# A change to a kernel

A Trainium2 kernel in raw Bass. Each change is traced through the code before it is run; then its result is given, and at the end why.

## The inputs

From the reference program:

~~~python
D_MODEL = 1024
BATCH = 1
SEQ = 512
DEPTH = 2
MEM_LEN = 256
D_FF = 2816
FFN_RES = 0.5
EPS = 1e-6
MIX_W = D_MODEL
CONV_W = D_MODEL // 4
CONV_LEN = 3
HG_HEAD_DIM = 64
HG_W = 3 * D_MODEL // 8
HG_HEADS = HG_W // HG_HEAD_DIM
HG_EXP_CLIP = 80.0
RW_HEAD_DIM = 64
RW_W = MIX_W - CONV_W - HG_W
RW_HEADS = RW_W // RW_HEAD_DIM
RW_DECAY_RANK = 64
RW_A_RANK = 64
RW_G_RANK = 128
RW_PROJ = 3 * RW_W + RW_DECAY_RANK + RW_A_RANK + RW_G_RANK
RW_SPLITS = (RW_W, 2 * RW_W, 3 * RW_W, 3 * RW_W + RW_DECAY_RANK, 3 * RW_W + RW_DECAY_RANK + RW_A_RANK)
RW_DECAY_SCALE = 0.606531
RW_GN_EPS = 64e-5
CONV_PROJ = 3 * CONV_W
HG_PROJ = 4 * HG_W
IN_W = CONV_PROJ + HG_PROJ + RW_PROJ
CHUNK = 64
XA_HEADS = 4
XA_HEAD_DIM = D_MODEL // XA_HEADS
DEPTH_2 = 1
A_HEADS = 4
A_QK_DIM = 64
A_V_DIM = 2 * A_QK_DIM
B_HEADS = 4
B_HEAD_DIM = 64
DILATED_PATTERNS = ((128, 1), (512, 4), (2048, 16))
DILATED_BLK = 128
C_HEADS = 4
C_HEAD_DIM = 64
IDX_HEADS = 8
IDX_DIM = 64
TOPK_MAX = 256
def setup_inputs(seed=0):
    out = dict(first_inputs(seed))
    for name, value in second_inputs(seed + 1).items():
        if name != "x":
            out[name + "_2"] = value
    return out
def setup_inputs(seed=0):
    import zlib
    import numpy as np
    out = dict(_drawn_inputs(seed))
    spreads = {}
    factors = {'conv_b': 3.071,
     'hgrn_lb_logits': 6.726,
     'hgrn_norm': 4.168,
     'rwkv_k_k': 6.96,
     'rwkv_ln_w': 4.694,
     'xattn_norm': 8.0,
     'mem_norm': 7.561,
     'ffn2_norm': 3.686,
     'lam_q1_2': 5.905,
     'lam_k1_2': 5.002,
     'norm_mem_2': 5.256,
     'norm_memkv_2': 3.691,
     'conv_b_2': 11.724,
     'lam_q2_2': 3.824,
     'lam_k2_2': 3.001}
    for name, (base, spread) in spreads.items():
        noise = np.random.default_rng([zlib.crc32(name.encode()), seed]).standard_normal(out[name].shape)
        drawn = base * np.exp(spread * noise) if base else spread * noise
        out[name] = jnp.asarray(drawn.astype(out[name].dtype))
    for name, factor in factors.items():
        out[name] = (out[name] * factor).astype(out[name].dtype)
    return out
~~~

## The kernel

This version passes the check below. Parts that the changes do not touch are left out, as marked.

~~~python
from contextlib import ExitStack, contextmanager
import math
import numpy as np
import concourse.bass as bass
from concourse import mybir
F32 = mybir.dt.float32
F32R = mybir.dt.float32r
I32 = mybir.dt.int32
ALU = mybir.AluOpType
ACT = mybir.ActivationFunctionType
AX = mybir.AxisListType
P = 128
D = 1024
S = 512
# ... lines 15 to 19 left out
C = 64
NCH = S // C
# ... lines 22 to 34 left out
U3 = 3 * S
# ... lines 36 to 90 left out
def stage(nc, *signals):
    with ExitStack() as held:
        sems = [held.enter_context(nc.semaphore(name)) for name in signals]
        with nc.Block(no_gpsimd_drain=True) as block:
            yield (block, *sems)
        first, last = min(s.num for s in sems), max(s.num for s in sems)
        nc.all_engine_barrier(sems_to_clear=range(first, last + 1))
def chain(engine, sem):
    count = [0]
    def link(instruction):
        instruction.then_inc(sem, 1)
        count[0] += 1
        engine.wait_ge(sem, count[0])
    return link
# ... lines 105 to 109 left out
        at = (nc.sbuf_base + 31) // 32 * 32
# ... lines 111 to 116 left out
        self.spare = sb("spare", [P, 2 * KD * S], at)
# ... lines 118 to 155 left out
        self.ps = held.enter_context(nc.psum_tensor("ps", [P, 8, 512], F32))
# ... lines 157 to 159 left out
    def c(self, name):
        return self.const[:, CONST[name][0]:CONST[name][0] + CONST[name][1]]
    def v1(self, name, k):
        at = self.layer * NV1 + VEC1[name][0] + k
# ... lines 164 to 175 left out
def rms_norm(core, src, gain, n_tok=S, dst=None, parts=None):
# ... lines 177 to 180 left out
    with stage(nc, "squared", "summed", "rooted", "inverted", "scaled", "upper", "lower") as (
            block, squared, summed, rooted, inverted, scaled, upper, lower):
        @block.scalar
        def _(act):
            for k in range(KD):
                act.activation(sq[:, k * n_tok:(k + 1) * n_tok], src(k), ACT.Square).then_inc(squared, 1)
            act.wait_ge(summed, 1)
            act.activation(root, core.ps[:, 0, 0:n_tok], ACT.Sqrt, bias=core.eps(), scale=1.0 / D).then_inc(rooted, 1)
            if parts:
                for k in range(KD):
                    act.wait_ge(scaled, k + 1)
                    act.activation(parts[0][:, k, :], whole[:, k, :], ACT.Copy).then_inc(upper, 1)
        @block.tensor
        def _(pe):
            for k in range(KD):
                pe.wait_ge(squared, k + 1)
                last = pe.matmul(core.ps[:, 0, 0:n_tok], core.c("ones"), sq[:, k * n_tok:(k + 1) * n_tok],
                                 start=(k == 0), stop=(k == KD - 1))
            last.then_inc(summed, 1)
        @block.vector
        def _(dve):
# ... lines 202 to 204 left out
            for k in range(KD):
                to = whole[:, k, :] if parts else dst(k)
# ... lines 207 to 214 left out
        self.core, self.halved, self.parted, self.used = core, halved, parted, used
# ... lines 216 to 221 left out
        core, total = self.core, len(self.plan)
# ... lines 223 to 229 left out
        core.ahead = []
        for j, block in enumerate(then):
# ... lines 232 to 236 left out
        core, j, width = self.core, n % RING, self.plan[n][2]
# ... lines 238 to 242 left out
        core, j, width = self.core, n % RING, self.plan[n][2]
# ... lines 244 to 247 left out
        core, j = self.core, n % RING
# ... lines 249 to 274 left out
        self.core, self.sems = core, dict(zip(names, sems))
# ... lines 276 to 291 left out
        ph, core = self.phase, self.phase.core
# ... lines 293 to 297 left out
        ph, core = self.phase, self.phase.core
# ... lines 299 to 308 left out
        ph, core = self.phase, self.phase.core
# ... lines 310 to 312 left out
        ph, core = self.phase, self.phase.core
# ... lines 314 to 316 left out
        ph, core = self.phase, self.phase.core
# ... lines 318 to 330 left out
        ph, core = self.phase, self.phase.core
# ... lines 332 to 335 left out
        ph, core = self.phase, self.phase.core
# ... lines 337 to 345 left out
        ph, core = self.phase, self.phase.core
# ... lines 347 to 349 left out
        ph, core = self.phase, self.phase.core
# ... lines 351 to 356 left out
        ph, core = self.phase, self.phase.core
# ... lines 358 to 360 left out
        ph, core = self.phase, self.phase.core
        act.wait_ge(ph["step"], 2)
        act.activation(core.total2, core.total2, ACT.Sqrt, bias=core.eps(),
                       scale=1.0 / D).then_inc(ph["rooted2"], 1)
# ... lines 365 to 369 left out
        ph, core = self.phase, self.phase.core
# ... lines 371 to 374 left out
        dve.tensor_tensor(core.total2, core.ps[:, 6, :], core.total[:, :], ALU.mult).then_inc(ph["step"], 1)
        dve.wait_ge(ph["step"], 1)
        dve.tensor_tensor(core.total2, core.total2, core.total[:, :], ALU.mult).then_inc(ph["step"], 1)
    def vector_root2(self, dve):
        ph, core = self.phase, self.phase.core
# ... lines 380 to 385 left out
        core = self.phase.core
# ... lines 387 to 403 left out
        self.phase, self.core, self.blocks, self.banks, self.norm = phase, phase.core, its_blocks, banks, norm
# ... lines 405 to 460 left out
        ph, core, p = self.phase, self.core, self.base + i // 2
        self.done(dve, i)
        ps = core.ps[:, self.bank(i), :]
# ... lines 464 to 475 left out
class ConvGated(Part):
    def __init__(self, phase, its_blocks, norm, x, first_half):
# ... lines 478 to 484 left out
        spare = self.core.spare
# ... lines 486 to 520 left out
    def taps(self, dve, i):
        ph, n = self.phase, self.base + i
        raw, to = self.raw[:, n % 4, :], self.conv[:, n % 4, :]
# ... lines 524 to 533 left out
        ph, core, k = self.phase, self.core, p - self.base // 2
# ... lines 535 to 538 left out
        ph, core, n = self.phase, self.core, self.base + i
# ... lines 540 to 576 left out
        ph, core = self.phase, self.core
# ... lines 578 to 586 left out
    def __init__(self, phase, its_blocks, banks, norm, x, dst, n_tok=S, source=None, first_banks=None):
        super().__init__(phase, its_blocks, banks, norm)
        self.x, self.dst, self.n_tok, self.source, self.first_banks = x, dst, n_tok, source, first_banks
# ... lines 590 to 611 left out
    def __init__(self, phase, its_blocks, x, tok_tiles, dst, bank_of, first_banks=None, columns=None):
        super().__init__(phase, its_blocks, ())
        self.columns = columns
        self.x, self.tok_tiles, self.dst, self.bank_of, self.first_banks = x, tok_tiles, dst, bank_of, first_banks
        self.base = phase.take("copied", 2 * tok_tiles)
    def tensor_all(self, pe):
        ph, core = self.phase, self.core
# ... lines 619 to 643 left out
class MixIn(Project):
    def __init__(self, phase, io, layer, norm, first_banks):
        core = phase.core
# ... lines 647 to 652 left out
        self.lb, self.keep, self.dec = core.small[:, 0:3], core.small[:, 3:6], core.small[:, 32:56]
# ... lines 654 to 665 left out
        ph, core = self.phase, self.core
# ... lines 667 to 684 left out
        link = chain(act, self.phase["step_a"])
# ... lines 686 to 689 left out
        ph, core = self.phase, self.core
# ... lines 691 to 733 left out
        link = chain(dve, self.phase["step_v"])
# ... lines 735 to 748 left out
    def vector_aside(self, dve, i, link):
        ph, core, p = self.phase, self.core, self.core.big
        three = lambda a: a.rearrange("p (m t) -> p m t", m=3)
# ... lines 752 to 842 left out
        self.phase, self.core, self.dram, self.gain = phase, phase.core, dram, gain
# ... lines 844 to 890 left out
        self.phase, self.core, self.q, self.mk, self.mv, self.parts = phase, phase.core, q, mk, mv, parts
# ... lines 892 to 898 left out
        ph, core, ps = self.phase, self.core, self.core.ps
# ... lines 900 to 932 left out
        ph, ps = self.phase, self.core.ps
# ... lines 934 to 959 left out
        ph, ps = self.phase, self.core.ps
# ... lines 961 to 985 left out
        self.phase, self.core = phase, phase.core
# ... lines 987 to 1002 left out
class Swiglu:
    def __init__(self, phase, w_in, w_out, layer, norm, x, scale, then, gate=Gated):
        n_in = 2 * HALF
        core = phase.core
# ... lines 1007 to 1009 left out
        at = phase.given["hidden"]
        given = lambda n: lambda pe: lambda k: pe.wait_ge(phase["hidden"], at + n * HALF + k + 1)
        self.parts = []
        for n in range(2):
            self.parts.append(gate(phase, ins[n], norm, x, n == 0))
            base = phase.given["added"]
            before = (lambda pe, i, base=base: pe.wait_ge(phase["added"], base - 2 + i)) if n else None
# ... lines 1017 to 1029 left out
        core, big = phase.core, phase.core.big
        self.phase, self.core = phase, core
# ... lines 1032 to 1091 left out
def to_token_major(core, moves):
    ps = core.ps
    n_moves = len(moves)
    with stage(core.nc, "turned", "copied_a", "copied_v") as (block, turned, copied_a, copied_v):
        @block.tensor
        def _(pe):
            for n, (src, _) in enumerate(moves):
                for q in range(4):
                    if n >= 2:
                        pe.wait_ge(copied_v if n % 2 else copied_a, 4 * (n // 2 - 1) + q + 1)
                    for m in range(3):
                        last = pe.transpose(ps[:, 4 * (n % 2) + q, m * P:(m + 1) * P], src(m, q),
                                            core.c("ident"))
                    last.then_inc(turned, 1)
        @block.scalar
        def _(act):
            for n in range(0, n_moves, 2):
                for q in range(4):
                    act.wait_ge(turned, 4 * n + q + 1)
                    act.activation(moves[n][1][:, q, :], ps[:, q, 0:384], ACT.Copy).then_inc(copied_a, 1)
        @block.vector
        def _(dve):
            for n in range(1, n_moves, 2):
                for q in range(4):
                    dve.wait_ge(turned, 4 * n + q + 1)
                    dve.tensor_copy(moves[n][1][:, q, :], ps[:, 4 + q, 0:384]).then_inc(copied_v, 1)
def half(h):
    return slice(C * h, C * h + C)
CORNERS = ((0, 0), (1, 1), (0, 1), (1, 0))
SYSTEMS = [(m, h, 2 * q + r) for m in range(3) for q in range(NCH // 2) for h, r in CORNERS]
def by_head(ps, base, m, h, c, n=1):
# ... lines 1123 to 1125 left out
def hgrn(core, g2, layer):
    nc, ps, big = core.nc, core.ps, core.big
    u = [core.scr[:, n, :] for n in range(9)]
    three = lambda a: a.rearrange("p (m t) -> p m t", m=3)
    q, k, v, g = (big[:, n:n + 3, :] for n in (HQ, HF, HI, HG))
    b, ke, qe = u[0], u[3], u[4]
    v_n, ke_n = (u[n].rearrange("p (q f) -> p q f", q=4) for n in (6, 7))
    att = u[8]
    dec = core.small[:, 32:56]
    to_token_major(core, [(tokens_of(v), v_n), (tokens_of(three(ke)), ke_n)])
    gap = [u[1], u[2], u[3]]
    with stage(nc, "step", "gapped", "grown", "formed", "scored", "picked", "moved", "lora_g") as (
            block, step, gapped, grown, formed, scored, picked, moved, lora_g):
        @block.sync
        def _(sp):
            sp.dma_start(core.scr[:, 5, 512:512 + 384], g2[layer]).then_inc(lora_g, 16)
            sp.wait_ge(lora_g, 16)
# ... lines 1143 to 1180 left out
        def _(act):
            act.activation(core.y[:, 0:2, :], big[:, 0:2, :], ACT.Copy).then_inc(moved, 1)
            for n in range(len(LEVELS)):
                act.wait_ge(gapped, 2 * (n + 1))
                act.activation(gap[n % 3], gap[n % 3], ACT.Exp).then_inc(grown, 1)
# ... lines 1186 to 1199 left out
    kv = u[3].rearrange("p (c f) -> p c f", c=NCH)
    state = core.spare[:, 0:9 * 192].rearrange("p (c f) -> p c f", c=9)
    sq, roots = three(u[0]), core.small[:, 64:88]
    with stage(nc, "inside", "added", "taken", "copied", "step", "carried", "crossed", "summed_v", "squared", "meant",
# ... lines 1204 to 1207 left out
        def _(pe):
            chunk_updates(pe, ps, added, ke_n, v_n)
            for m in range(3):
                if m == 2:
                    pe.wait_ge(taken, 2)
# ... lines 1213 to 1215 left out
            pe.wait_ge(taken, 4)
            for m in range(3):
                if m:
                    pe.wait_ge(copied, m)
                state_outputs(pe, ps, crossed, state, lambda m, h, c: three(qe)[half(h), m, c * C:(c + 1) * C], 2, [m])
            pe.wait_ge(copied, 3)
# ... lines 1222 to 1228 left out
        def _(act):
            act.wait_ge(added, 1)
            take_updates(act, ps, kv, taken)
            for m in range(3):
                act.wait_ge(inside, m + 1)
                copy_by_parity(act, ps, m, o, copied, 4)
            for m in range(3):
                act.wait_ge(summed_v, 2 * (m + 1))
# ... lines 1237 to 1240 left out
        def _(dve):
            link = chain(dve, step)
            link(dve.memset(state[:, 0, :], 0.0))
            dve.wait_ge(taken, 4)
            dv = dec.rearrange("p (m c) -> p m c", m=3)
# ... lines 1246 to 1251 left out
            for m in range(3):
                dve.wait_ge(crossed, m + 1)
                dve.wait_ge(copied, m + 1)
                for h in range(2):
                    dve.tensor_tensor(o[half(h), m, :], o[half(h), m, :], ps[half(h), (2 * m + h + 2) % 8, :],
                                      ALU.add).then_inc(summed_v, 1)
            dve.wait_ge(summed_v, 6)
# ... lines 1259 to 1270 left out
        at = (4 * m + q) * 2
        last = pe.matmul(core.ps[:, bank, at:at + 2], squares[:, q * P:(q + 1) * P], core.c("pair")[:, 0:P:C],
                         start=True, stop=True)
    return last
def spread_to_heads(pe, core, bank, m, roots):
    for q in range(4):
        for h in range(2):
            at = (4 * m + q) * 2 + h
            last = pe.matmul(core.ps[half(h), bank, q * P:(q + 1) * P], roots[:, at:at + 1].to_broadcast([P, C]),
                             core.c("ident"), start=True, stop=True)
    return last
def att_of(att, m, h, c):
    at = ((h * 4 + c // 2) * 3 + m) * C
    return att[half(c % 2), at:at + C]
def chunk_outputs(pe, ps, done, terms, base=0, tiles=range(3)):
    for m in tiles:
        for q in range(NCH // 2):
            for h, r in CORNERS:
                (lhs, rhs), = terms(m, h, 2 * q + r)
                last = pe.matmul(ps[half(h), (base + 2 * m + r) % 8, q * C:(q + 1) * C], lhs, rhs, start=True, stop=True)
        last.then_inc(done, 1)
def copy_by_parity(act, ps, m, o, taken, base=0):
    dst = o[:, m, :].rearrange("p (q r t) -> p r q t", r=2, t=C)
    bank = (base + 2 * m) % 8
    act.activation(dst, ps[:, bank:bank + 2, 0:256].rearrange("p r (q t) -> p r q t", t=C), ACT.Copy).then_inc(taken, 1)
def chunk_updates(pe, ps, done, left, right):
    for m in range(3):
        for q in range(NCH // 2):
            for h, r in CORNERS:
                at = slice((2 * m + h) * C, (2 * m + h + 1) * C)
                last = pe.matmul(ps[half(h), 2 * r + q // 2, q % 2 * 192 + m * C:q % 2 * 192 + (m + 1) * C],
                                 left[half(r), q, at], right[half(r), q, at], start=True, stop=True)
    last.then_inc(done, 1)
def take_updates(act, ps, kv, taken):
    dst = kv.rearrange("p (b q r) f -> p b q r f", b=2, r=2)
    for bank in range(4):
        r, b = divmod(bank, 2)
        act.activation(dst[:, b, :, r, :], ps[:, bank, 0:384].rearrange("p (q f) -> p q f", q=2),
                       ACT.Copy).then_inc(taken, 1)
def state_outputs(pe, ps, done, state, q, base, tiles):
    for m in tiles:
        for c in range(NCH):
            for h in range(2):
                last = pe.matmul(ps[half(h), (base + 2 * m + h) % 8, c * C:(c + 1) * C], state[half(h), c, m * C:(m + 1) * C],
                                 q(m, h, c), start=True, stop=True)
        last.then_inc(done, 1)
def by_parity(ps, m, h, c):
# ... lines 1318 to 1325 stand in the diff
    a = [flat(big[:, 3 * n:3 * n + 3, :]) for n in range(9)]
    spare = core.spare
    three = lambda x: x.rearrange("p (m t) -> p m t", m=3)
    r, k, v = a[6], a[7], a[8]
    lora_w, lora_g = core.scr[:, 5, 0:384], core.scr[:, 5, 512:512 + 384]
    log_w, gate_a, cum_w, kk = flat(big[:, 2:5, :]), s[4], s[6], s[7]
    g, bonus = a[0], a[1]
    ar = flat(big[:, 6:12, :]).rearrange("p (w m c t) -> p w m c t", w=2, m=3, c=NCH)
    a_flat = a[2]
    b_hat, k_hat = a[4], a[5]
    dec = core.small[:, 32:56]
    chunks = lambda x: x.rearrange("p (m c t) -> p m c t", m=3, c=NCH)
    roots = core.small[:, 64:88]
    with stage(nc, "step", "squared", "summed", "rooted", "inverted", "spread", "rated", "bonus_sum", "shifted",
               "grown", "low_rank", "opened", "cum") as (
            block, step, squared, summed, rooted, inverted, spread, rated, bonus_sum, shifted, grown, low_rank, opened, cum):
        norm, prod, e_in, e_out, e_prev = s[0], s[1], s[2], s[3], s[8]
        @block.vector
        def _(dve):
            link = chain(dve, step)
            for m in range(3):
                dve.tensor_tensor_scan(three(cum_w)[:, m], core.c("runs"), three(log_w)[:, m], 0.0, ALU.mult,
# ... lines 1348 to 1350 left out
            for m in range(3):
                link(dve.tensor_scalar(three(kk)[:, m], three(k)[:, m], core.v1("k_k", m), None, ALU.mult))
            dve.tensor_tensor(norm, kk, kk, ALU.mult).then_inc(squared, 1)
            dve.wait_ge(opened, 3)
            for m in range(3):
                link(dve.tensor_scalar(three(prod)[:, m], three(gate_a)[:, m], -1.0, core.v1("k_a", m), ALU.add, ALU.mult))
            link(dve.scalar_tensor_tensor(k, prod, 1.0, k, ALU.add, ALU.mult))
            for m in range(3):
                last = dve.scalar_tensor_tensor(three(prod)[:, m], three(r)[:, m], core.v1("r_k", m), three(k)[:, m],
# ... lines 1360 to 1402 left out
        def _(act):
            for m in range(3):
                act.wait_ge(low_rank, m + 1)
                act.activation(three(gate_a)[:, m], ps[:, m, :], ACT.Sigmoid, bias=core.v1("a0", m)).then_inc(opened, 1)
            act.wait_ge(shifted, 1)
            for m in range(3):
                act.wait_ge(low_rank, m + 4)
                act.activation(three(g)[:, m], ps[:, 3 + m, :], ACT.Copy).then_inc(opened, 1)
# ... lines 1411 to 1415 left out
    v_n, k_n, b_n, a_n = (s[n].rearrange("p (q f) -> p q f", q=4) for n in range(4))
    to_token_major(core, [(tokens_of(three(v)), v_n), (tokens_of(three(k_hat)), k_n),
                          (tokens_of(three(b_hat)), b_n), (tokens_of(three(a_flat)), a_n)])
    n_t, ka, rb, rk, inv = s[4], s[5], s[6], s[7], s[8]
    inv_t = a[4]
# ... lines 1421 to 1423 left out
    with stage(nc, "made", "masked", "inverse", "step") as (block, made, masked, inverse, step):
# ... lines 1425 to 1427 left out
        def _(pe):
            for n, lhs in enumerate((b_hat, k_hat)):
                for q in range(NCH // 2):
# ... lines 1431 to 1437 left out
                    last.then_inc(made, 1)
            pe.wait_ge(masked, 16)
            for g in range(2):
# ... lines 1441 to 1446 left out
                last.then_inc(made, 1)
        @block.vector
        def _(dve):
            for n, (from_a, from_r) in enumerate(((n_t, rb), (ka, rk))):
                for q in range(NCH // 2):
                    dve.wait_ge(made, 4 * n + q + 1)
                    dve.tensor_tensor(pair_of(from_a, q), made_pair(0, q), many(core.c("before"), 2, 3),
                                      ALU.mult).then_inc(masked, 1)
                    dve.tensor_tensor(pair_of(from_r, q), made_pair(1, q), many(core.c("upto"), 2, 3),
                                      ALU.mult).then_inc(masked, 1)
            for g in range(2):
                dve.wait_ge(made, 9 + g)
# ... lines 1459 to 1462 left out
            dve.tensor_tensor(place(inv_t), place(n_t), many(core.c("lev")[:, 0:C], 8), ALU.mult).then_inc(inverse, 1)
            dve.wait_ge(inverse, 2)
            inv_q = inv.rearrange("p (b n t) -> p b n t", b=4, n=6)
            dve.tensor_tensor(inv_q, inv_q, many(core.c("eye"), 4), ALU.add).then_inc(step, 1)
            dve.wait_ge(inverse, 3)
            dve.tensor_tensor(place(inv_t), place(inv_t), many(core.c("eye"), 8), ALU.add).then_inc(step, 1)
            dve.wait_ge(step, 2)
# ... lines 1470 to 1472 left out
    with stage(nc, "blank", "made_x", "took_x", "made_t", "took_t", "made_tt", "took_tt") as (
# ... lines 1474 to 1487 left out
        def _(pe):
            for n, size in enumerate(sizes):
# ... lines 1490 to 1494 left out
                for h in range(2):
                    pe.wait_ge(took_x, 4 * n + 2 * (h + 1))
                    if n < n_merge - 1:
                        products(pe, h, 1, inv_t, x, 0, size, made_t)
                    pe.wait_ge(blank, n + 1)
                    products(pe, h, 0, x, inv_t, 1, size, made_tt)
        @block.scalar
        def _(act):
            for n, size in enumerate(sizes):
                if n >= 2:
                    act.wait_ge(made_tt, 2 * (n - 1))
                zeros = core.c("eye")[:, 0:1].unsqueeze(1).to_broadcast([P, U3 // 2 // size, size])
                act.activation(columns(xs[n % 2], 1, size), zeros, ACT.Copy, scale=0.0).then_inc(blank, 1)
        @block.vector
        def _(dve):
            for n, size in enumerate(sizes):
                mask = core.c("low")[:, n * 32:(n + 1) * 32].rearrange("p (k t) -> p k t", t=size).unsqueeze(1)
                for h in range(2):
                    dve.wait_ge(made_x, 2 * n + h + 1)
                    for r in range(2):
                        dve.tensor_tensor(of_head(xs[n % 2], h)[half(r)].rearrange(
                            "p (n k s t) -> p n k s t", n=12, s=2, t=size)[:, :, :, 0],
                            gain(r, h, 0).rearrange("p (n k t) -> p n k t", n=12, t=size),
                            mask[half(r)].to_broadcast([C, 12, 32 // size, size]), ALU.mult).then_inc(took_x, 1)
                for h in range(2):
                    if n < n_merge - 1:
                        dve.wait_ge(made_t, 2 * n + h + 1)
                        for r in range(2):
                            to = columns(of_head(inv, h)[half(r)], 0, size)
                            dve.tensor_tensor(to, to, gain(r, h, 1).rearrange("p (k t) -> p k t", t=size),
                                              ALU.add).then_inc(took_t, 1)
                    dve.wait_ge(made_tt, 2 * n + h + 1)
                    for r in range(2):
# ... lines 1528 to 1643 stand in the diff
        tile = lambda t, m: three(t)[:, m]
        @block.tensor
        def _(pe):
            for m in range(3):
                pe.matmul(ps[:, m, :], core.c("pair"), tile(y, m), start=True, stop=True).then_inc(meant, 1)
            for m in range(3):
                pe.wait_ge(squared, m + 1)
                sums_by_token(pe, core, 6, m, sq[:, m]).then_inc(var_sum, 1)
            pe.wait_ge(inverted, 1)
            for m in range(3):
                spread_to_heads(pe, core, 3 + m, m, roots).then_inc(spread, 1)
        @block.scalar
        def _(act):
            for m in range(3):
                act.wait_ge(centred, m + 1)
                act.activation(sq[:, m], tile(y, m), ACT.Square).then_inc(squared, 1)
            act.wait_ge(var_sum, 3)
            act.activation(roots, ps[:, 6, 0:24], ACT.Sqrt, bias=core.eps(1), scale=1.0 / C).then_inc(rooted, 1)
# ... lines 1662 to 1684 left out
AQ, AK, BQ, BK, CQ, CK, IQ, VN, IK = 0, 4, 8, 10, 12, 14, 16, 20, 28
IK_BLOCK = VN
QT = S // P
# ... lines 1688 to 1692 left out
        def _(dve):
            link = chain(dve, step)
            four = lam[0:64, 0:4].rearrange("p (a b) -> p a b", b=2)
            dve.tensor_tensor(lam[0:64, 4:6], four[:, :, 0], four[:, :, 1], ALU.mult).then_inc(prod, 1)
            dve.wait_ge(weighed, 1)
            link(dve.tensor_scalar(core.small[:, 72:104], core.ps[:, 2, 0:32], IDX ** -0.5, None, ALU.mult))
            dve.wait_ge(exped, 1)
            link(dve.tensor_tensor(core.small[:, 64:65], lam[:, 7:8], lam[:, 6:7], ALU.subtract))
            link(dve.tensor_scalar(core.small[:, 64:65], core.small[:, 64:65], -LAM_INIT, None, ALU.add))
        @block.scalar
        def _(act):
            act.wait_ge(summed, 1)
            act.activation(lam[:, 6:8], core.ps[:, 0, 0:2], ACT.Exp).then_inc(exped, 1)
        @block.tensor
        def _(pe):
            for i in range(QT):
                last = pe.matmul(core.ps[:, 2, 8 * i:8 * i + 8], core.scr[:, 0, i * P:(i + 1) * P],
                                 core.c("ident")[:, 0:8], start=True, stop=True)
            last.then_inc(weighed, 1)
            pe.wait_ge(prod, 1)
            pe.matmul(core.ps[:, 0, 0:2], core.c("ones")[0:64, :], lam[0:64, 4:6], start=True, stop=True).then_inc(summed, 1)
def select_keys_and_bias(core, rel_bias, reach_rows, reach_flags, skewed):
    nc, ps = core.nc, core.ps
# ... lines 1716 to 1724 left out
    with stage(nc, "scored", "clipped", "added", "step", "maxed0", "maxed1", "maxed2", "out0", "out1", "out2",
# ... lines 1726 to 1729 left out
        def _(sp):
# ... lines 1731 to 1733 left out
            sp.wait_ge(copied, HEADS)
            sp.dma_start(skewed, core.spare[:, 0:HEADS * REACH]).then_inc(kept, 16)
# ... lines 1736 to 1741 left out
        def _(pe):
# ... lines 1743 to 1751 left out
            for h in range(HEADS):
                if h >= 2:
                    pe.wait_ge(copied, h - 1)
# ... lines 1755 to 1757 left out
                last.then_inc(made, 1)
        @block.scalar
        def _(act):
# ... lines 1761 to 1767 left out
            for h in range(HEADS):
                act.wait_ge(made, h + 1)
                b = 4 + 2 * (h % 2)
                act.activation(spread[:, h, :], ps[:, b:b + 2, :].rearrange("p b x -> p (b x)")[:, 0:REACH],
                               ACT.Copy).then_inc(copied, 1)
# ... lines 1773 to 1806 left out
def block2_attention(core):
    nc, ps, big = core.nc, core.ps, core.big
    bias = core.scr[:, 0:4, :].rearrange("p a t -> p (a t)").rearrange("p (h k) -> p h k", h=HEADS)
    unpicked = core.scr[:, 4, :].rearrange("p (n k) -> p n k", n=3)
    free = flat(core.scr[:, 5:9, :])
    probs = free[:, 0:4 * 2 * S].rearrange("p (n w k) -> p n w k", n=4, w=2)
    turned_sb = free[:, 4 * 2 * S:4 * 3 * S].rearrange("p (n k) -> p n k", n=4)
    v_n = flat(big[:, VN:VN + 8, :]).rearrange("p (t f) -> p t f", t=QT)
# ... lines 1815 to 1824 left out
    with stage(nc, "scored", "biased", "topped", "exped", "inverted", "shared", "turned", "turned_out", "gathered",
# ... lines 1826 to 1829 left out
        def _(pe):
# ... lines 1831 to 1846 left out
            def gather(n):
# ... lines 1848 to 1852 left out
                to = ps[:, 6 + n % 2, 0:P] if h < 4 else ps[half(h % 2), 6 + n % 2, 0:P]
# ... lines 1854 to 1949 left out
        def _(act):
            for h in range(4):
                act.activation(sq[:, h, :], out[:, h, :], ACT.Square).then_inc(squared, 1)
            act.wait_ge(summed, 1)
            act.activation(roots, ps[:, 4, 0:16], ACT.Sqrt, bias=core.eps(), scale=1.0 / P).then_inc(rooted, 1)
# ... lines 1955 to 1969 left out
        def _(dve):
            link = chain(dve, step)
            link(dve.tensor_scalar(core.small[:, 65:66], core.v2("subln", 0), 1.0 - LAM_INIT, None, ALU.mult))
            dve.wait_ge(rooted, 1)
            dve.reciprocal(roots, roots).then_inc(inverted, 1)
            for h in range(4):
                dve.wait_ge(spread, h + 1)
                link(dve.scalar_tensor_tensor(out[:, h, :], out[:, h, :], core.small[:, 65:66], ps[:, h, :], ALU.mult,
                                              ALU.mult))
# ... lines 1979 to 1982 left out
    at = layer * NV1 + VEC1[name][0]
# ... lines 1984 to 1987 left out
        core = Core(nc, held)
# ... lines 1989 to 2040 left out
        def _(act):
            act.wait_ge(shifted, L)
            act.activation(core.small[:, 8:8 + 3 * L], core.small[:, 8:8 + 3 * L], ACT.Exp).then_inc(exped, 1)
def ffn1_and_mix(phase, io, layer, norm):
    core = phase.core
# ... lines 2046 to 2058 left out
        def _(sp):
            phase.stream.sync(sp, blocks(io["mix_out"], 0, KD * P, KEPT), mix.sync)
            sp.wait_ge(phase["lora"], 16)
        @block.tensor
        def _(pe):
            ffn.tensor_all(pe)
            mix.tensor_all(pe)
        @block.scalar
        def _(act):
            first_scalar(act)
            ffn.scalar_all(act)
            mix.scalar_all(act)
        @block.vector
        def _(dve):
            first_vector(dve)
            ffn.vector_all(dve)
            mix.vector_all(dve)
def between(core, io, layer):
    nc, last = core.nc, layer == L - 1
# ... lines 2078 to 2106 left out
        def _(sp):
            attention.sync(sp)
            if last:
                sp.dma_start(core.small[0:64, 56:60], io["lam"]).then_inc(phase["lam_in"], 16)
            phase.stream.sync(sp, then, None if last else mix.sync)
            sp.wait_ge(phase["lam_in" if last else "lora"], 16)
        @block.tensor
        def _(pe):
            attention.tensor_all(pe)
            ffn2.tensor_all(pe)
            if last:
                w_in.tensor_all(pe)
                values.tensor_all(pe)
            else:
                ffn1.tensor_all(pe)
                mix.tensor_all(pe)
        @block.scalar
        def _(act):
            attention.scalar_all(act)
            ffn2.scalar_all(act)
            if last:
                w_in.scalar_all(act)
                values.scalar_all(act)
            else:
                ffn1.scalar_all(act)
                mix.scalar_all(act)
# ... lines 2133 to 2156 left out
        last = Norm(phase, v2("final2"), core.xb)
        ffn = Swiglu(phase, io["up"], io["down"], 0, to_ffn, core.xb, 1.0, last, ConvGated)
        @block.sync
        def _(sp):
            attention.sync(sp)
            phase.stream.sync(sp)
            for k in range(KD):
                sp.wait_ge(ended, k + 1)
                sp.dma_start(out[:, k, :], core.resid[:, k, :]).then_inc(stored, 16)
            sp.wait_ge(stored, 16 * KD)
        @block.tensor
        def _(pe):
            attention.tensor_all(pe)
            ffn.tensor_all(pe)
            last.tensor_sum(pe)
        @block.scalar
        def _(act):
            attention.scalar_all(act)
            ffn.scalar_all(act)
            last.scalar_root(act)
        @block.vector
        def _(dve):
            attention.vector_all(dve)
            ffn.vector_all(dve)
            last.vector_root(dve)
            for k in range(KD):
                h = core.resid[:, k, :]
                dve.scalar_tensor_tensor(h, h, last.gain(k), core.root[:, :], ALU.mult, ALU.mult).then_inc(ended, 1)
# ... lines 2185 to 2249 left out
~~~

## The check

Each version is built for the chip and then run in the instruction-level simulator with its race detector on. The run must end, and the outputs must be finite and agree with the reference within bounds. A version can fail by a data race, a semaphore race, a deadlock, NaN or inf, wrong values, a read of memory that it has not written, or a refusal by the build. The simulator fills memory that was never written with NaN and refuses most reads of bytes that still belong to an earlier tile. The race detector takes semaphore waits and drains, with what follows from them, as order. Queue order serves between TensorE's matmuls and transposes, except in the row-tile case below; on another engine it does not order a compute instruction's write after an earlier compute instruction's read, whatever the distance. It also counts as data races, when nothing orders them, two engines on one PSUM bank and 32-partition quadrant, reads included; two matmuls from different row tiles of one tiling mode into one bank and quadrant; and two Pool instructions in which different Q7 cores both read or both write the same 16 partitions, the cores being counted from each operand's start partition. A wait on an engine's compute instruction covers its earlier compute instructions. Most reads of SBUF or PSUM bytes last written under another tensor's name are refused, padding included.

## Change 1, to the kernel above

~~~diff
--- before.py
+++ after.py
@@ -1318,8 +1318,6 @@
     r = c % 2
     n = c // 2 * 3 + m
     return ps[half(r), 4 * r + 2 * h + n // 8, n % 8 * C:(n % 8 + 1) * C]
-def parity_banks(ps, r, h):
-    return ps[half(r), 4 * r + 2 * h:4 * r + 2 * h + 2, :].rearrange("p b t -> p (b t)")[:, 0:12 * C]
 def rwkv(core):
     nc, ps, big = core.nc, core.ps, core.big
     s = [core.scr[:, n, :] for n in range(9)]
@@ -1528,116 +1526,158 @@
                         to = columns(of_head(inv_t, h)[half(r)], 1, size)
                         dve.tensor_tensor(to, to, gain(r, h, 0).rearrange("p (k t) -> p k t", t=size),
                                           ALU.add).then_inc(took_tt, 1)
-    q1, from_v = a[6], a[7]
-    from_state = spare[:, 0:U3]
-    state = spare[:, U3:U3 + 9 * 192].rearrange("p (c f) -> p c f", c=9)
+    q1, from_v, from_state, onto_state = a[6], a[7], s[4], s[8].rearrange("p (c f) -> p c f", c=NCH)
     kv = a[8].rearrange("p (c f) -> p c f", c=NCH)
-    u_all, y = s[8], a[5]
+    state = spare[:, 0:NCH * 384].rearrange("p (c m f) -> p c m f", c=NCH, m=3)
+    y = a[5]
     head = lambda m, h: slice((2 * m + h) * C, (2 * m + h + 1) * C)
-    with stage(nc, "made", "taken") as (block, made, taken):
+    with stage(nc, "blank", "started", "first_v", "solved", "joined", "read_out", "updated", "out_0", "taken_s", "taken_1",
+               "taken_v", "scaled_w", "grown_r", "taken_kv", "state_0", "state_1", "step_0", "step_1", "crossed",
+               "y_done") as (
+            block, blank, started, first_v, solved, joined, read_out, updated, out_0, taken_s, taken_1, taken_v, scaled_w,
+            grown_r, taken_kv, state_0, state_1, step_0, step_1, crossed, y_done):
+        solved_at = lambda m, h, c: ps[half(c % 2), 4 * h + 2 * (c % 2) + (c // 2 * 3 + m) // 8,
+                                       (c // 2 * 3 + m) % 8 * C:((c // 2 * 3 + m) % 8 + 1) * C]
+        solved_of = lambda r, h: ps[half(r), 4 * h + 2 * r:4 * h + 2 * r + 2, :].rearrange("p b t -> p (b t)")[:, 0:12 * C]
+        updated_at = lambda m, h, c: ps[half(h), 2 * (c % 2) + c // 4, c // 2 % 2 * 192 + m * C:c // 2 % 2 * 192 + (m + 1) * C]
+        out_at = lambda m, h, c: ps[half(h), 4 + 2 * (c % 2) + m // 2, (4 * m + c // 2) % 8 * C:((4 * m + c // 2) % 8 + 1) * C]
+        tile_out = lambda m: ps[:, 4 + m // 2:8:2, m % 2 * 256:m % 2 * 256 + 256].rearrange("p r (q t) -> p r q t", t=C)
+        apart = lambda x: x.rearrange("p (q r t) -> p r q t", r=2, t=C)
+        token = lambda x, m, h, c: x[half(c % 2), c // 2, head(m, h)]
+        dv = dec.rearrange("p (m c) -> p m c", m=3)
+        m3 = lambda x: x.rearrange("p (m e) -> p m e", m=3)
+        last_there = lambda m, c: m == 2 and c in (2, 3, 5, 6)
+        def each(chunks_of=range(NCH)):
+            for m in range(3):
+                for q in range(NCH // 2):
+                    for h, r in CORNERS:
+                        if 2 * q + r in chunks_of:
+                            yield m, h, 2 * q + r
         @block.tensor
         def _(pe):
             for h in range(2):
                 for m in range(3):
                     for c in range(NCH):
-                        last = pe.matmul(by_parity(ps, m, h, c), att_of(ka, m, h, c),
-                                         v_n[half(c % 2), c // 2, head(m, h)], start=True, stop=True)
-                last.then_inc(made, 1)
+                        last = pe.matmul(solved_at(m, h, c), att_of(inv_t, m, h, c), token(a_n, m, h, c), start=True,
+                                         stop=True)
+                last.then_inc(started, 1)
             for h in range(2):
-                pe.wait_ge(taken, 2 * (h + 1))
+                pe.wait_ge(taken_s, 2 * (h + 1))
                 for m in range(3):
                     for c in range(NCH):
-                        last = pe.matmul(by_parity(ps, m, h, c), att_of(inv_t, m, h, c), att_of(q1, m, h, c),
-                                         start=True, stop=True)
-                last.then_inc(made, 1)
-            for m, n_taken in ((0, 6), (2, 6), (1, 8)):
-                pe.wait_ge(taken, n_taken)
-                chunk_outputs(pe, ps, made, lambda m, h, c: [
-                    (a_n[half(c % 2), c // 2, head(m, h)], att_of(inv_t, m, h, c))], 0, [m])
-            pe.wait_ge(taken, 11)
-            chunk_updates(pe, ps, made, k_n, v_n)
+                        last = pe.matmul(solved_at(m, h, c), att_of(ka, m, h, c), token(v_n, m, h, c), start=True, stop=True)
+                last.then_inc(first_v, 1)
+            pe.wait_ge(taken_1, 2)
+            for b in range(2):
+                for h, r in CORNERS:
+                    pe.matmul(ps[half(h), 2 * r + b, 0:384].rearrange("p (n t) -> p n t", t=C), core.c("eye")[half(r), :],
+                              core.c("eye")[half(r), :].unsqueeze(1).to_broadcast([C, 6, C]), start=True, stop=False)
+            for m, h, c in each(range(1, NCH - 1)):
+                last = pe.matmul(updated_at(m, h, c), att_of(from_state, m, h, c), token(b_n, m, h, c), start=False,
+                                 stop=last_there(m, c))
+            last.then_inc(joined, 1)
+            pe.wait_ge(taken_1, 4)
+            for m, h, c in each(range(1, NCH)):
+                last = pe.matmul(out_at(m, h, c), att_of(from_state, m, h, c), att_of(rb, m, h, c), start=True, stop=True)
+            last.then_inc(read_out, 1)
+            for h, free, n in ((0, scaled_w, 4), (1, grown_r, 2)):
+                pe.wait_ge(free, n)
+                for m in range(3):
+                    for c in range(NCH):
+                        last = pe.matmul(solved_at(m, h, c), att_of(inv_t, m, h, c), att_of(q1, m, h, c), start=True,
+                                         stop=True)
+                last.then_inc(solved, 1)
+            pe.wait_ge(taken_v, 2)
+            for m, h, c in each(range(NCH - 1)):
+                pe.matmul(updated_at(m, h, c), token(k_n, m, h, c), token(v_n, m, h, c), start=(m == 0 and c // 2 % 2 == 0),
+                          stop=False)
+            pe.wait_ge(taken_v, 4)
+            for m, h, c in each(range(NCH - 1)):
+                last = pe.matmul(updated_at(m, h, c), token(b_n, m, h, c), att_of(from_v, m, h, c), start=False,
+                                 stop=last_there(m, c))
+            last.then_inc(updated, 1)
+            for m, h, c in each():
+                pe.matmul(out_at(m, h, c), token(v_n, m, h, c), att_of(rk, m, h, c), start=(m % 2 == 0 and c < 2),
+                          stop=False)
+            for m, h, c in each():
+                last = pe.matmul(out_at(m, h, c), att_of(from_v, m, h, c), att_of(rb, m, h, c), start=False, stop=False)
+            last.then_inc(out_0, 1)
+            pe.wait_ge(taken_kv, 4)
+            pe.wait_ge(blank, 1)
+            for c in range(1, NCH):
+                for h, there, made in ((0, state_0, step_0), (1, state_1, step_1)):
+                    pe.wait_ge(there, c)
+                    if c < NCH - 1:
+                        for m in range(3):
+                            last = pe.matmul(ps[half(h), h, m * C:(m + 1) * C], onto_state[half(h), c, m * C:(m + 1) * C],
+                                             state[half(h), c, m, h * C:(h + 1) * C], start=True, stop=True)
+                        last.then_inc(made, 1)
+                if c == 1:
+                    pe.wait_ge(grown_r, 3)
+                for m in range(3):
+                    at = (4 * m + c // 2) % 8 * C
+                    last = pe.matmul(ps[:, 4 + 2 * (c % 2) + m // 2, at:at + C], state[:, c, m, :], ar[:, 1, m, c],
+                                     start=False, stop=(m >= 1 and c >= NCH - 2))
+            last.then_inc(crossed, 1)
+        @block.gpsimd
+        def _(pool):
+            pool.memset(spare[:, 0:NCH * 384], 0.0).then_inc(blank, 1)
         @block.scalar
         def _(act):
-            for n, dst in enumerate((q1, from_v)):
+            for n, (dst, made, taken) in enumerate(((q1, first_v, taken_1), (from_v, solved, taken_v))):
                 for h in range(2):
-                    act.wait_ge(made, 2 * n + h + 1)
+                    act.wait_ge(made, h + 1)
                     for r in range(2):
-                        act.activation(dst[half(r), h * U3 // 2:(h + 1) * U3 // 2], parity_banks(ps, r, h),
+                        act.activation(dst[half(r), h * U3 // 2:(h + 1) * U3 // 2], solved_of(r, h),
                                        ACT.Copy).then_inc(taken, 1)
-            for n, m in enumerate((0, 2, 1)):
-                act.wait_ge(made, 5 + n)
-                copy_by_parity(act, ps, m, three(from_state), taken, 0)
-            act.wait_ge(made, 8)
-            take_updates(act, ps, kv, taken)
-    with stage(nc, "step", "u_made", "u_done", "s_made", "s_done", "crossed", "inside", "copied", "summed_v") as (
-            block, step, u_made, u_done, s_made, s_done, crossed, inside, copied, summed_v):
-        m3 = lambda t: t.rearrange("p (m e) -> p m e", m=3)
-        held = lambda t, c: t.rearrange("p (h q f) -> p h q f", h=2, q=4)[half(c % 2), :, c // 2, :]
-        @block.tensor
-        def _(pe):
-            for c in range(NCH):
-                pe.wait_ge(s_done, c + 1)
-                for m in range(3):
-                    for h in range(2):
-                        last = pe.matmul(ps[half(c % 2), h, m * C:(m + 1) * C],
-                                         three(from_state)[half(h), m, c * C:(c + 1) * C],
-                                         state[half(h), c, m * C:(m + 1) * C], start=True, stop=True)
-                last.then_inc(u_made, 1)
-                if c >= 2:
-                    pe.wait_ge(summed_v, 2 * (c - 1))
-                for m in range(3):
-                    for h in range(2):
-                        last = pe.matmul(ps[half(h), 4 + 2 * (c % 2) + h, m * C:(m + 1) * C], state[half(h), c, m * C:(m + 1) * C],
-                                         ar[half(h), 1, m, c], start=True, stop=True)
-                last.then_inc(crossed, 1)
-                pe.wait_ge(u_done, c + 1)
-                for m in range(3):
-                    for h in range(2):
-                        last = pe.matmul(ps[half(h), 2, m * C:(m + 1) * C], b_n[half(c % 2), c // 2, head(m, h)],
-                                         att_of(u_all, m, h, c), start=True, stop=True)
-                last.then_inc(s_made, 1)
-                if c:
-                    pe.wait_ge(copied, c)
-                for m in range(3):
-                    for h in range(2):
-                        pe.matmul(ps[half(h), 3, m * C:(m + 1) * C], att_of(u_all, m, h, c), att_of(rb, m, h, c),
-                                  start=True, stop=False)
-                    for h in range(2):
-                        to = ps[half(h), 3, m * C:(m + 1) * C]
-                        last = pe.matmul(to, v_n[half(c % 2), c // 2, head(m, h)], att_of(rk, m, h, c), start=False,
-                                         stop=True)
-                last.then_inc(inside, 1)
-        @block.scalar
-        def _(act):
-            for c in range(NCH):
-                act.wait_ge(inside, c + 1)
-                act.activation(chunks(y)[:, :, c, :], m3(ps[:, 3, 0:192]), ACT.Copy).then_inc(copied, 1)
+            act.wait_ge(updated, 1)
+            act.wait_ge(blank, 1)
+            for h, there in ((0, state_0), (1, state_1)):
+                act.activation(state[half(h), 1, :, h * C:(h + 1) * C], m3(ps[half(h), 0, 0:192]), ACT.Copy).then_inc(there, 1)
+            to = kv.rearrange("p (b q r) f -> p b q r f", b=2, r=2)
+            for r, b, q0, n in ((1, 0, 0, 2), (0, 0, 1, 1), (0, 1, 0, 2), (1, 1, 0, 1)):
+                act.activation(to[:, b, q0:q0 + n, r, :],
+                               ps[:, 2 * r + b, q0 * 192:(q0 + n) * 192].rearrange("p (q f) -> p q f", q=n),
+                               ACT.Copy).then_inc(taken_kv, 1)
+            act.wait_ge(out_0, 1)
+            act.wait_ge(crossed, 1)
+            for m in (0, 2):
+                act.activation(apart(three(y)[:, m]), tile_out(m), ACT.Copy).then_inc(y_done, 1)
         @block.vector
         def _(dve):
-            link = chain(dve, step)
-            dve.memset(state[:, 0, :], 0.0).then_inc(s_done, 1)
-            dve.wait_ge(s_done, 1)
-            dv = dec.rearrange("p (m c) -> p m c", m=3)
-            def add_crossed(c):
-                dve.wait_ge(crossed, c + 1)
-                dve.wait_ge(copied, c + 1)
-                for h in range(2):
-                    at = chunks(y)[half(h), :, c, :]
-                    dve.tensor_tensor(at, at, m3(ps[half(h), 4 + 2 * (c % 2) + h, 0:192]),
-                                      ALU.add).then_inc(summed_v, 1)
-            for c in range(NCH):
-                link(dve.tensor_tensor(kv[:, c, :], kv[:, c, :], state[:, c, :], ALU.add))
-                dve.wait_ge(u_made, c + 1)
-                dve.tensor_tensor(held(u_all, c), held(from_v, c), ps[half(c % 2), 0:2, 0:192], ALU.add).then_inc(u_done, 1)
-                if c:
-                    add_crossed(c - 1)
-                dve.wait_ge(s_made, c + 1)
-                link(dve.tensor_tensor(state[:, c + 1, :], kv[:, c, :], ps[:, 2, 0:192], ALU.add))
-                dve.tensor_tensor(m3(state[:, c + 1, :]), m3(state[:, c + 1, :]),
-                                  dv[:, :, c:c + 1].to_broadcast([P, 3, C]), ALU.mult).then_inc(s_done, 1)
-                dve.wait_ge(s_done, c + 2)
-            add_crossed(NCH - 1)
-            dve.wait_ge(summed_v, 2 * NCH)
+            for h in range(2):
+                dve.wait_ge(started, h + 1)
+                for r in range(2):
+                    dve.tensor_copy(from_state[half(r), h * U3 // 2:(h + 1) * U3 // 2], solved_of(r, h)).then_inc(taken_s, 1)
+            dve.wait_ge(joined, 1)
+            to = onto_state.rearrange("p (b q r) f -> p b q r f", b=2, r=2)
+            for r, b, q0, n in ((1, 0, 0, 2), (0, 0, 1, 1), (0, 1, 0, 2), (1, 1, 0, 1)):
+                before = 4 * b + 2 * q0 + r - 1
+                dve.tensor_tensor(
+                    to[:, b, q0:q0 + n, r, :].rearrange("p q (m e) -> p q m e", m=3),
+                    ps[:, 2 * r + b, q0 * 192:(q0 + n) * 192].rearrange("p (q m e) -> p q m e", q=n, m=3),
+                    dv[:, :, before:before + 2 * n - 1:2].rearrange("p m q -> p q m").unsqueeze(3).to_broadcast([P, n, 3, C]),
+                    ALU.mult).then_inc(scaled_w, 1)
+            dve.wait_ge(read_out, 1)
+            read = ar[:, 1].rearrange("p m (q r) t -> p r m q t", r=2)
+            for r in range(2):
+                q0 = 1 - r
+                dve.tensor_tensor(read[:, r, :, q0:], read[:, r, :, q0:],
+                                  ps[:, 4 + 2 * r:6 + 2 * r, :].rearrange("p b t -> p (b t)")[:, 0:12 * C].rearrange(
+                                      "p (m q t) -> p m q t", m=3, t=C)[:, :, q0:, :], ALU.add).then_inc(grown_r, 1)
+            dve.wait_ge(grown_r, 2)
+            dve.tensor_tensor(ar[:, 1, :, 1:], ar[:, 1, :, 1:],
+                              dv[:, :, 0:NCH - 1].unsqueeze(3).to_broadcast([P, 3, NCH - 1, C]),
+                              ALU.mult).then_inc(grown_r, 1)
+            dve.wait_ge(taken_kv, 4)
+            for c in range(1, NCH - 1):
+                for h, there, made in ((0, state_0, step_0), (1, state_1, step_1)):
+                    dve.wait_ge(made, c)
+                    dve.tensor_tensor(state[half(h), c + 1, :, h * C:(h + 1) * C], m3(kv[half(h), c, :]),
+                                      m3(ps[half(h), h, 0:192]), ALU.add).then_inc(there, 1)
+            dve.wait_ge(crossed, 1)
+            dve.tensor_copy(apart(three(y)[:, 1]), tile_out(1)).then_inc(y_done, 1)
+            dve.wait_ge(y_done, 3)
     with stage(nc, "meant", "centred", "squared", "var_sum", "rooted", "inverted", "spread", "scaled", "shifted",
                "gated") as (block, meant, centred, squared, var_sum, rooted, inverted, spread, scaled, shifted, gated):
         sq = three(s[5])
~~~

### Trace

1. Hunks, in order.
   - `parity_banks` is removed. Its only printed uses are in the replaced code, and `solved_of` takes its role.
   - New homes: `from_state` = s[4], `onto_state` = s[8], and block-diagonal `state` in spare[0:3072]. q1, from_v, kv and y stay in a[6], a[7], a[8] and a[5].
   - Two stages become one with 21 semaphores. PE does the solves, W = I + ..., read-out, updates, outputs and a scan. Pool clears `state`. ACT copies q1, from_v, state 1, kv and y tiles 0 and 2. DVE copies from_state, scales W, grows r, adds state and copies y tile 1.
   - All eight PSUM banks are used.

2. Space and buffers. The old code used 1536 + 9*192 = 3264 columns of spare, and the new one uses 3072. `onto_state` is 8*192 = 1536 columns, one scr row. s[4] held n_t and s[8] held inv. This stage reads neither by those names; it reads inv_t (a[4]) and s[0..3], s[5..7]. Each new buffer is written before it is read: from_state by `taken_s`, onto_state by `scaled_w`, state by `blank` and `state_h`.

3. Does the solve layout match `att_of`? `solved_at` puts (m,h,c) in bank 4h+2(c%2)+n//8 with n = c//2*3+m. `solved_of(r,h)` flattens two banks to 12 blocks, copied to columns h*768. `att_of` reads ((h*4+c//2)*3+m)*64 = h*768+64n. The layouts match.

4. Row tiles. In the solves, contraction half c%2 goes only to banks 4h+2(c%2) and the next. The eye matmul contracts half(r) into bank 2r+b. `updated_at` uses 2(c%2)+c//4, and `out_at` uses 4+2(c%2)+m//2. Each bank therefore keeps one row tile through those phases. In the scan, h=1 writes bank 1 half 1 from row tile 1, where row tile 0 wrote before. `pe.wait_ge(taken_kv, 4)`, whose ACT copies follow `updated`, separates them. The full-height cross matmuls belong to another tiling mode.

5. Accumulation bits. The Trainium skill's PSUM page says a starting matmul clears bits for the whole bank on the quadrants it writes. The eye matmul starts once per bank and half, so the joined products add to I. In `updated`, start holds for m=0 and c = 0, 1, 4, 5, the first write of each bank and half. Later slots find clear bits and overwrite, and b_n/from_v then adds. In the outputs, start at m = 0, 2 with c = 0, 1 covers banks 4, 6 and 5, 7; m=1 shares 4 and 6 without a start. Stops: `last_there` gives c = 2, 3, 5, 6, the last used slot of each bank, and the scan stops at m = 1, 2 with c = 6, 7. The unused slots of chunks 0 and 7 in the W phase are never read. Nothing here goes wrong.

6. Is the algebra the same? The old state after chunk c was dec_c*(kv + S + b u). The new state[c] omits dec_{c-1}, which is instead folded into onto_state and into ar. In the W scaling, (r,b,q0,n) = (1,0,0,2) gives chunks 1, 3 with decays 0, 2; (0,0,1,1) gives chunk 2 with decay 1; (0,1,0,2) gives 4, 6 with 3, 5; (1,1,0,1) gives 5 with 4. `ar[:, 1, :, 1:]` is multiplied by decays 0..6. from_state^T b_n is [key × new key], the orientation lhsT needs. The read-out add takes q0=1 for r=0 (chunks 2, 4, 6) and q0=0 for r=1 (1, 3, 5, 7), exactly the seven chunks written. Values agree.

7. Early semaphores.
   - `started` 1: DVE reads banks 0–3 while PE writes 4–7. `taken_s` 2 frees 0–3 for first_v, and 4 frees 4–7.
   - ACT copies q1 from 0–3 while DVE is on 4–7. `taken_1` 2 precedes the eye matmuls, and 4 precedes the read-out.
   - DVE scales W from 0–3 after `joined`, while ACT is on 4–7.
   - Solve h=0 waits `scaled_w` 4; h=1 waits `grown_r` 2, when both DVE reads of 4–7 are done. The third grown_r op touches only SBUF, after `dve.wait_ge(grown_r, 2)`.
   - `taken_v` 2 and 4 free the banks for updates and outputs.

   In all of these DVE and ACT stay in opposite halves of the banks.

8. Scan. ACT waits `blank` and `updated`, writes state[1] and raises state_0 and state_1 to 1, then makes four kv copies.
   - c=1: PE waits state_0 ≥ 1, writes bank 0 half 0, step_0=1. The same follows for h=1 in bank 1 half 1. Then it waits grown_r 3 and crosses into banks 6, 7.
   - DVE adds kv[1] and makes state_0=2.
   - c=4: PE waits for 4, and DVE then makes 5.
   - c=7: PE waits for 7 (one from ACT plus six from DVE), makes no step and crosses.

   Counts meet, so there is no deadlock. Could DVE's increment satisfy PE's wait for 1 instead of ACT's? No: DVE waits for step ≥ 1, which PE raises only after that wait. The off-diagonal zeros come from Pool's memset, which `pe.wait_ge(blank, 1)` orders. DVE's later writes follow Pool through `made`.

9. Tail, on ACT:
   `act.wait_ge(crossed, 1)`, then `for m in (0, 2): act.activation(apart(three(y)[:, m]), tile_out(m), ...)`.
   Tail, on DVE:
   `dve.wait_ge(crossed, 1)`, then `dve.tensor_copy(apart(three(y)[:, 1]), tile_out(1))`.
   `tile_out(m)` is `ps[:, 4 + m // 2:8:2, m % 2 * 256:m % 2 * 256 + 256]`. For m=0 that is banks 4 and 6, columns 0–255. For m=1, 1//2 = 0 gives banks 4 and 6 again, columns 256–511. For m=2 it is banks 5 and 7. All use 128 partitions.

10. Does anything order ACT's m=0 read against DVE's m=1 read? Both engines are released by the same increment of `crossed`. ACT's extra wait, `out_0`, was met before that. DVE's `dve.wait_ge(y_done, 3)` stands after its own copy, and ACT has no wait on y_done. The two reads are unordered on the same banks in all four quadrants. The Trainium skill's PSUM page counts a ScalarE read with a VectorE read on one bank and quadrant as a collision, disjoint columns included. The check counts it as a data race. The split (0, 2) against 1 does not follow the bank pairs.

11. Remaining places. The y destinations are disjoint columns. y_done is waited only at 3, its total. Operands: each DVE op has at most one PSUM input, Pool touches only SBUF, and no access pattern leaves its tensor. These raise nothing.

12. Weighing. The only fault found is the tail: ACT's copy of tile 0 and DVE's copy of tile 1 both read banks 4 and 6 with no wait between them. It holds on every schedule, since no semaphore path joins the two. Values, counts and space hold. The forecast is a data race reported on PSUM banks 4 and 6 at the end of the new stage.

Verdict before the run: it fails with a data race (chance of passing: 4 in 100).

### Result

The version failed with a data race.

~~~text
PsumBankConflict: PSUM bank conflict (core 0): Activation READ(ps) and the earlier DVE READ(ps) both use PSUM bank 4, partitions 0-31, and nothing orders them: the earlier instruction is DVE instruction #545 and engine Activation is only synchronized with DVE instructions through #544.
Prior Instruction I-6699 : DVE TensorCopy wait:S[crossed]>=1 out=[dt.float32@big_54_set+8192:[[14848, 128], [64, 2], [128, 4], [1, 64]]] in=[dt.float32@ps_set+2304:[[4096, 128], [1024, 2], [1, 256]]]  update:S[y_done]++1
Current Instruction I-6653 : ACT Activation wait:S[crossed]>=1 out=[dt.float32@big_54_set+7680:[[14848, 128], [64, 2], [128, 4], [1, 64]]] in=[dt.float32@ps_set+2048:[[4096, 128], [1024, 2], [1, 256]], 0, 1, 0] func=ActivationFunctionType.Copy  update:S[y_done]++1
~~~

## Trying a fix

Step 10 found this. The ACT read at `ps_set+2048` is tile 0; the earlier DVE read at `ps_set+2304` is tile 1, 256 columns into the same bank 4. A repair must split by bank pair: tiles 0 and 1 on ACT, tile 2 on DVE.

~~~diff
--- before.py
+++ after.py
@@ -1642,5 +1642,5 @@
             act.wait_ge(out_0, 1)
             act.wait_ge(crossed, 1)
-            for m in (0, 2):
+            for m in (0, 1):
                 act.activation(apart(three(y)[:, m]), tile_out(m), ACT.Copy).then_inc(y_done, 1)
         @block.vector
@@ -1677,5 +1677,5 @@
                                       m3(ps[half(h), h, 0:192]), ALU.add).then_inc(there, 1)
             dve.wait_ge(crossed, 1)
-            dve.tensor_copy(apart(three(y)[:, 1]), tile_out(1)).then_inc(y_done, 1)
+            dve.tensor_copy(apart(three(y)[:, 2]), tile_out(2)).then_inc(y_done, 1)
             dve.wait_ge(y_done, 3)
     with stage(nc, "meant", "centred", "squared", "var_sum", "rooted", "inverted", "spread", "scaled", "shifted",
~~~

ACT now reads only banks 4 and 6, and DVE only banks 5 and 7, so the two copies share no bank. All three tiles of `y` are still written once, and `y_done` still reaches 3 with the same wait. No new semaphore or space is needed. What remains is a fault that the stop at this conflict may have hidden, chiefly wrong values from the new scan; the recounted algebra makes that unlikely. Chance of passing: 90 in 100.

The patched version passed the check.

The run confirms the patch: no conflict is reported and the outputs agree with the reference, though the patched version was not run on a chip. It cures the fault and gives up nothing of the change: ACT still copies two tiles and DVE one, with no wait between them. "A repair must split by bank pair" is false: a DVE wait for `y_done` of 1 before its copy would order the two reads too.

## Why change 1 failed

The deciding rule is the check's: two engines on one PSUM bank and quadrant, reads included, need an order. Before the change, ACT copied `y` out of bank 3 while DVE added from banks 4 to 7, and DVE also waited on `copied`.

A chip would be exposed too: the Trainium skill's PSUM page reports overlapping ScalarE and VectorE reads of one bank and quadrant raising `PSUM_COLLISION`, mostly with wrong data. That overlap here is not run.

The trace in hindsight. The forecast was right, and for the real cause: steps 9 and 10 decide the case, and both hold. The message confirms bank 4; bank 6 follows from the same slices.

Step 1 is false in "21 semaphores": the stage names 20, from `blank` to `y_done`.

The pass of the patched version, which leaves the rest alone, supports steps 3 to 8 on layout, accumulation, decay and counts in the simulator.

To carry over. When PSUM evacuation is split between ScalarE and VectorE after one shared wait, compute each tile's banks and quadrants, and either give the engines different ones or put a wait between the reads that share one, since two unordered reads of different columns in one bank and quadrant still conflict.
